# A change to a kernel

A Trainium2 kernel in Tile. Each change is traced through the code before it is run; then its result is given, and at the end why.

## The inputs

From the reference program:

~~~python
D_MODEL = 1024
BATCH = 1
SEQ = 256
DEPTH = 1
GRID_W = 64
CTX_LEN = 256
GLA_HEADS = 4
GLA_DK = 64
GLA_DV = 128
GLA_WIDTH = GLA_HEADS * GLA_DV
GATE_RANK = 16
GATE_NORMALIZER = 16.0
CHUNK = 64
POOL_WINDOWS = (2, 4, 8, 16)
POOL_GROUP = 128
POOL_WIDTH = POOL_GROUP * len(POOL_WINDOWS)
MIX_WIDTH = GLA_WIDTH + POOL_WIDTH
Q_COLS = GLA_HEADS * GLA_DK
K_COLS = GLA_HEADS * GLA_DK
V_COLS = GLA_WIDTH
G_COLS = GLA_WIDTH
A_COLS = 2 * GATE_RANK
P_COLS = POOL_WIDTH
OFF_K = Q_COLS
OFF_V = OFF_K + K_COLS
OFF_G = OFF_V + V_COLS
OFF_A = OFF_G + G_COLS
OFF_P = OFF_A + A_COLS
IN_COLS = OFF_P + P_COLS
N_GROUPS = 4
EXPERTS_PER_GROUP = 8
N_EXPERTS = N_GROUPS * EXPERTS_PER_GROUP
TOP_K_INNER = 2
D_EXPERT = 256
EPS = 1e-6
Q_BLOCK = 128
ROPE_THETA = 10000.0
GN_EPS = 1e-5
NEG_BIG = -1e30
A_HEADS = 8
A_HEAD_DIM = 64
IDX_HEADS = 8
IDX_DIM = 64
TOPK_MAX = 256
A_WIDTH = A_HEADS * A_HEAD_DIM
R_HEADS = 4
R_QK_DIM = 128
R_V_DIM = 256
R_WIDTH = R_HEADS * R_V_DIM
D_FF = 2816
def setup_inputs(seed=0):
    out = dict(first_inputs(seed))
    for name, value in second_inputs(seed + 1).items():
        if name != "x":
            out[name + "_2"] = value
    return out
def setup_inputs(seed=0):
    import zlib
    import numpy as np
    out = dict(_drawn_inputs(seed))
    spreads = {}
    factors = {'gla_norm_g': 2.784,
     'pool_scale': 3.337,
     'ffn1_norm_2': 4.737,
     'mix_norm_2': 2.789,
     'ret_gn_2': 6.997,
     'ffn2_norm_2': 5.49,
     'ple_norm_2': 8.0}
    for name, (base, spread) in spreads.items():
        noise = np.random.default_rng([zlib.crc32(name.encode()), seed]).standard_normal(out[name].shape)
        drawn = base * np.exp(spread * noise) if base else spread * noise
        out[name] = __import__('jax').numpy.asarray(drawn.astype(out[name].dtype))
    for name, factor in factors.items():
        out[name] = (out[name] * factor).astype(out[name].dtype)
    return out
~~~

## The kernel

This version passes the check below. Parts that the changes do not touch are left out, as marked.

~~~python
from contextlib import ExitStack, contextmanager
import numpy as np
import concourse.bass as bass
import concourse.tile as tile
from concourse import mybir
from concourse._compat import with_exitstack
F32 = mybir.dt.float32
F32R = mybir.dt.float32r
I32 = mybir.dt.int32
BF16 = mybir.dt.bfloat16
AF = mybir.ActivationFunctionType
ALU = mybir.AluOpType
AX = mybir.AxisListType
PSUM = bass.MemoryType.PSUM
P = 128
D = 1024
KD = 8
NE = 32
NU = 11
CAP = 32
NEG = -1e30
GONE = -3e38
TWO_PI_A = 6.28125
TWO_PI_B = float(np.float32(2 * np.pi - 6.28125))
TWO_PI_C = float(2 * np.pi - 6.28125 - float(np.float32(2 * np.pi - 6.28125)))
PI_SAFE = 3.1415925
def shape_constants():
    k = np.arange(P)[:, None]
    m = np.arange(P)[None, :]
    same = (k // 64) == (m // 64)
    blocks = [
# ... lines 32 to 34 left out
        np.concatenate([k // 64 == m[:, 0:32], k // 64 == m[:, 0:32] - 2, np.tile(np.arange(1, 33)[None, :], (P, 1)),
# ... lines 36 to 42 left out
    ]
    cst = np.stack(blocks, 1).astype(np.float32).reshape(P, -1)
    def window(n, w):
        lo = w // 2
        hi = w - 1 - lo
        i = np.arange(n)
        a, b = np.clip(i - lo, 0, n), np.clip(i + hi + 1, 0, n)
        mat = (i[None, :] >= a[:, None]) & (i[None, :] < b[:, None])
        return mat / (b - a)[:, None]
# ... lines 52 to 71 left out
def body(ctx: ExitStack, tc: tile.TileContext, I, out, dbg=None):
    nc = tc.nc
    mm = nc.tensor.matmul
    V, S, G = nc.vector, nc.scalar, nc.gpsimd
    cp = ctx.enter_context(tc.tile_pool(name="cp", bufs=1))
    xp = ctx.enter_context(tc.tile_pool(name="xp", bufs=1))
    gp4 = ctx.enter_context(tc.tile_pool(name="gp4", bufs=10))
    gp2 = ctx.enter_context(tc.tile_pool(name="gp2", bufs=7))
    gp1 = ctx.enter_context(tc.tile_pool(name="gp1", bufs=6))
    sp = ctx.enter_context(tc.tile_pool(name="sp", bufs=2))
    psa = ctx.enter_context(tc.tile_pool(name="psa", bufs=4, space=PSUM))
    psb = ctx.enter_context(tc.tile_pool(name="psb", bufs=4, space=PSUM))
    ends = {"left": ctx.enter_context(ExitStack()), "right": ctx.enter_context(ExitStack())}
    kinds, turn_of = {}, {}
    SHAPES = {"g4": ([P, 1024], F32), "raw": ([P, 2048], F32), "hi": ([P, 1024], F32R), "lo": ([P, 1024], F32R), "mw": ([P, 3, 2 * D], F32)}
    def weight_pools(side, *pools):
        ends[side].close()
        for kind in SHAPES:
            kinds[kind] = [x for x in kinds.get(kind, []) if x[0] != side]
            turn_of[kind] = 0
        for kind, bufs in pools:
            name = f"{kind}{side[0]}{sum(x[0] == side for x in kinds[kind])}"
            pool = ends[side].enter_context(tc.tile_pool(name=name, bufs=bufs, side=side, reuse_waits="tile"))
            kinds[kind] += [(side, pool)] * bufs
    def weight(kind, name=None, dt=None):
        of = kinds[kind]
        pool = of[turn_of[kind] % len(of)][1]
        turn_of[kind] += 1
        shape, dt0 = SHAPES[kind]
        return pool.tile(shape, dt or dt0, tag=kind, name=name or kind)
    def t4x(name, dt=F32):
        return weight("g4", name, dt)
    weight_pools("left", ("raw", 3), ("hi", 4), ("lo", 4), ("g4", 4))
    weight_pools("right", ("raw", 2), ("hi", 2), ("lo", 2))
    def acc():
        return psa.tile([P, 512], F32, tag="acc", name="acc")
    def bank():
        return psb.tile([P, 512], F32, tag="mm", name="mm")
    def small(n, name, bufs=2, dt=F32):
        return sp.tile([P, n], dt, tag=name, name=name, bufs=bufs)
    def t4(name, dt=F32):
        return gp4.tile([P, 1024], dt, tag="g4", name=name)
    def t2(name, dt=F32):
        return gp2.tile([P, 512], dt, tag="g2", name=name)
    def t1(name, dt=F32):
        return gp1.tile([P, 256], dt, tag="g1", name=name)
    def blocks(name, n, dt=F32, x=0):
        tiles = [(t4x if i < x else t4)(f"{name}{i}", dt).rearrange("p (a b) -> p a b", b=256) for i in range((n + 3) // 4)]
        return [tiles[k // 4][:, k % 4, :] for k in range(n)], tiles
    def blocks2(name, n, x=0):
        tiles = [(t4x if i < x else t4)(f"{name}{i}", F32R).rearrange("p (a i b) -> p a i b", a=2, i=2) for i in range(n // 2)]
        return [tiles[k // 2][:, k % 2] for k in range(n)]
    def show(name, ap):
        if dbg is not None and name in dbg:
            nc.sync.dma_start(dbg[name], ap)
    def v2(ap):
        return ap.rearrange("p (a b) -> p a b", a=2)
    def v4(ap):
        return ap.rearrange("p (a b) -> p a b", a=4)
    def load(src, a, b):
        t = weight("raw")
        v = t[:, : a * b].rearrange("p (a b) -> p a b", a=a)
        asked[:] = [nc.sync.dma_start(v, src)]
        return v
# ... lines 136 to 138 left out
    def after(instructions):
        with ExitStack() as order:
            for i in instructions:
                order.enter_context(tc.issue_after(i.ins))
            yield
    def split(raw):
        a, b = raw.shape[1], raw.shape[2]
        hi = weight("hi")
        lo = weight("lo")
        h = hi[:, : a * b].rearrange("p (a b) -> p a b", a=a)
        l = lo[:, : a * b].rearrange("p (a b) -> p a b", a=a)
        with after(behind):
            split_act(h, l, raw)
        return h, l
    def kxn(w, k0, nk, c0, n):
        return load(w[k0 * P:(k0 + nk) * P, c0:c0 + n].rearrange("(k p) f -> p k f", p=P), nk, n)
    def split_act(hi, lo, src):
        S.copy(hi, src)
        return V.tensor_tensor(lo, src, hi.bitcast(F32), op=ALU.subtract)
    newton = []
    def rsqrt(ss, n, scale, eps, name, ss2=None):
# ... lines 160 to 162 left out
        if ss2 is not None:
            if eps:
                V.tensor_scalar(v, ss, ss2, eps / scale, op0=ALU.add, op1=ALU.add)
            else:
                V.tensor_tensor(v, ss, ss2, op=ALU.add)
        elif eps:
            V.tensor_scalar(v, ss, eps / scale, None, op0=ALU.add)
        else:
            v = ss
        bits = 0x5F3759DF - float(np.log2(-f0)) * 2.0 ** 23 - 2.0 ** 31
        V.tensor_scalar(z.bitcast(I32), v.bitcast(I32), -0.5, bits, op0=ALU.mult, op1=ALU.add)
        for f in (f0, f1):
            if n == 1:
                V.tensor_scalar(t, z, v, z, op0=ALU.mult, op1=ALU.mult)
            else:
                V.tensor_tensor(t, z, v, op=ALU.mult)
                V.tensor_tensor(t, t, z, op=ALU.mult)
            if f == f0:
                V.scalar_tensor_tensor(t, t, 10.0 / 3.0 / (f * f), t, op0=ALU.subtract, op1=ALU.mult)
                V.scalar_tensor_tensor(z, t, 5.0 / f ** 4, z, op0=ALU.add, op1=ALU.mult)
            else:
                newton[:] = [V.scalar_tensor_tensor(z, t, 3.0 / (f * f), z, op0=ALU.subtract, op1=ALU.mult)]
        return z
    def rms(xt):
        ss = small(2, "rmsss", 4)
        junk = gp2.tile([P, 1024], BF16, tag="g2", name="junk")
        for i in range(2):
            c = slice(i * 512, (i + 1) * 512)
            S.activation(junk[:, c], xt[:, c], AF.Square, accum_out=ss[:, i:i + 1])
        return rsqrt(ss[:, 0:1], 1, 1.0 / D, 1e-6, "rms", ss[:, 1:2])
    def row_bcast(dst, row, n):
        nc.sync.dma_start(dst, bass.AP(tensor=row.tensor, offset=row.offset, ap=[[0, P], [1, n]]))
        return dst
    cst = cp.tile([P, 4, P], F32, name="cst")
# ... lines 197 to 199 left out
    LF, LB, SF, SB, AFW = (tri[:, i * P:(i + 1) * P] for i in range(5))
# ... lines 201 to 207 left out
    g2T = cp.tile([P, KD], F32, name="g2T")
    nc.scalar.dma_start(g2T.rearrange("p (b k) -> p b k", k=4), I["norm2_g"][0].rearrange("(b p k) -> p b k", p=P, k=4))
    xres = xp.tile([P, 2, D], F32, name="xres")
    xT2 = xp.tile([P, KD, 2, 256], F32R, name="xT2")
    xTh, xTl = xT2[:, :, 0, :], xT2[:, :, 1, :]
    cstr = cp.tile([P, 3, P], F32R, name="cstr")
    identr, onesr, strictr = (cstr[:, i, :] for i in range(3))
    CI = cp.tile([P, 2, 32], F32R, name="CI")
    vT = cp.tile([P, 36], F32, name="vT")
    sT = cp.tile([P, KD, 32], F32, name="sT")
# ... lines 218 to 227 left out
    def tok_mm(pa, lhs, w, c0, n, starts, stops, kh, skip=(0, 0)):
        raw = kxn(w, 4 * kh, 4, c0, n)
        for k2 in range(2):
            hi, lo = split(raw[:, 2 * k2:2 * k2 + 2, :])
            for s, (h_, l_) in enumerate(lhs):
                for t in range(2):
                    c = slice(t * P, (t + 1) * P)
                    for kk in range(2):
                        k = 4 * kh + 2 * k2 + kk
                        o, z = pa[s][t][:, skip[s]:n], slice(skip[s], n)
                        mm(o, h_[k][:, c], hi[:, kk, z], start=k == starts, stop=False)
                        mm(o, l_[k][:, c], hi[:, kk, z], start=False, stop=False)
                        mm(o, h_[k][:, c], lo[:, kk, z], start=False, stop=k == stops)
    def tok_panel(lhs, w, c0, n, skip=(0, 0), between=None):
        pa = [(acc(), acc()) for _ in lhs]
        for kh in range(2):
            tok_mm(pa, lhs, w, c0, n, 0, KD - 1, kh, skip)
            if between:
                between()
        return pa
    def col_block(raw, x2, nk):
        hi, lo = split(raw)
        pb = bank()
        for k in range(nk):
            mm(pb, hi[:, k, :], x2[k], start=k == 0, stop=False, skip_group_check=True)
        for k in range(nk):
            mm(pb[:, 0:256], lo[:, k, :], x2[k][:, 0:256], start=False, stop=k == nk - 1, skip_group_check=True)
        return pb
    def halves(dst, pb):
        S.copy(dst, pb[:, 256:512])
        V.tensor_tensor(dst, dst, pb[:, 0:256], op=ALU.add)
    ended = []
    def down(w, nk, hh, hl, order=None, between=None):
        pa = [[acc() for _ in range(2)] for _ in range(2)]
        order = order or list(range(0, nk, 2))
        seq = [k + kk for k in order for kk in range(2)]
        def step(k, t, hi, lo, ns=(0, 1)):
            c = slice(t * P, (t + 1) * P)
            for n in ns:
                mm(pa[t][n], hh[k][:, c], hi[:, 0, n * 512:(n + 1) * 512], start=k == seq[0], stop=False)
            for n in ns:
                mm(pa[t][n], hl[k][:, c], hi[:, 0, n * 512:(n + 1) * 512], start=False, stop=False)
            for n in ns:
                last = mm(pa[t][n], hh[k][:, c], lo[:, 0, n * 512:(n + 1) * 512], start=False, stop=k == seq[-1])
            return last
        late = []
        for k0 in order:
            if between and k0 == order[len(order) // 2]:
                between()
            raw = kxn(w, k0, 2, 0, D)
            for kk in range(2):
                parts = split(raw[:, kk:kk + 1, :])
                step(k0 + kk, 0, *parts)
                if k0 + kk in seq[-4:]:
                    late.append((k0 + kk, parts))
                else:
                    step(k0 + kk, 1, *parts)
        for n in range(2):
            for k, parts in late:
                ended[:] = [step(k, 1, *parts, ns=(n,))]
        return pa
    def ffn_pair(wg, wu, c0, hh, hl, k0):
        rg, ru = kxn(wg, 0, 8, c0[0], 256), kxn(wu, 0, 8, c0[1], 256)
        for m in range(2):
            sg, su = t1("ffsg"), t1("ffsu")
            for dst, raw in ((sg, rg), (su, ru)):
                halves(dst, col_block(raw[:, :, m * P:(m + 1) * P], xT2_, KD))
            S.activation(sg, sg, AF.Silu)
            V.tensor_tensor(sg, sg, su, op=ALU.mult)
            split_act(hh[k0 + m], hl[k0 + m], sg)
    xTh_ = [xTh[:, k, :] for k in range(KD)]
    xTl_ = [xTl[:, k, :] for k in range(KD)]
    xT2_ = [xT2[:, k].rearrange("p i c -> p (i c)") for k in range(KD)]
    b12 = t2("b12")[:12, :]
    def ada_load(k, c0, nk, n):
        return kxn(I["w_ada"][0], k, nk, c0, n)
    w_ada0 = [kxn(I["w_ada"][0], k, 1, 0, 2048) for k in range(3)]
    nc.sync.dma_start(b12, I["b_ada"][0].rearrange("(j n) -> j n", n=512))
    cin = [t4x("cin"), t4x("cin")]
    for t in range(2):
        nc.sync.dma_start(cin[t], I["ctx"][0, t * P:(t + 1) * P, :])
        nc.sync.dma_start(xres[:, t, :], I["x"][0, t * P:(t + 1) * P, :])
    def ada_row(pa, w, k, nch):
        for j in range(nch):
            mm(pa[32 * j:32 * j + 32, :], sT[:, k, :], w[:, 512 * j:512 * j + 512], start=k == 0, stop=False)
    def ada_end(pa, j0, nch):
        for j in range(nch):
            sel = ident[:12, j0 + j:j0 + j + 1].to_broadcast([12, 32])
            mm(pa[32 * j:32 * j + 32, :], sel, b12, start=False, stop=True)
        row = t2("modrow")
        S.copy(row[:32 * nch, :], pa[:32 * nch, :])
        return row
    def ada_wide(j):
        part = t4x("ada")
        G.memset(part, 0.0)
        nc.sync.dma_start(part[0:1, :], I["b_ada"][0:1, j * D:(j + 1) * D])
        return part
    def ada_step(part, j, k2):
        w = load(I["w_ada"][0, 2 * k2 * P:(2 * k2 + 2) * P, j * D:(j + 1) * D].rearrange("(k p) f -> p k f", p=P), 2, D)
        for kk in range(2):
            V.scalar_tensor_tensor(part, w[:, kk, :], sT[:, 2 * k2 + kk, 0:1], part, op0=ALU.mult, op1=ALU.add)
    def spread(part, add=None, mul=None):
        for n in range(2):
            c = slice(n * 512, (n + 1) * 512)
            pb = bank()
            mm(pb, ones, part[:, c], start=True, stop=True)
            if mul is None:
                S.copy(part[:, c], pb)
            else:
                V.scalar_tensor_tensor(part[:, c], pb, add, mul[:, c], op0=ALU.add, op1=ALU.mult)
    wa = t1("wa").rearrange("p (k f) -> p k f", f=32)
    wd = t2("wd")[:65, :]
    V.memset(wd, 0.0)
    def norm_T(src, name):
        xn = [t4("xn"), t4("xn")]
        dst, tiles = blocks(name, KD)
        rr = [rms(src[t]) for t in range(2)]
        for t in range(2):
# ... lines 346 to 358 left out
    for k in range(KD):
        w = w_ada0.pop(0) if w_ada0 else kxn(I["w_ada"][0], k, 1, 0, 2048)
        ada_row(pa, w[:, 0, :], k, 4)
    row = ada_end(pa, 0, 4)
# ... lines 363 to 366 left out
    nc.sync.dma_start(wd[64:65, :], I["b_decay"][0:1].rearrange("o d k -> o (d k)"))
    tri0 = weight("raw")[:, 0:640]
    nc.sync.dma_start(tri0, I["cst"][:, 512:])
    V.tensor_copy(tri, tri0)
# ... lines 371 to 373 left out
    modT = cp.tile([P, 4, 4, 2], F32, name="modT")
    V.tensor_copy(modT, pt.rearrange("p (s j c) -> p j s c", s=4, c=32)[:, :, :, 0:2])
    modT = modT.rearrange("p j s v -> p (j s) v")
    gaT = cp.tile([P, KD, 2], F32, name="gaT")
    V.tensor_scalar(gaT, modT[:, 8:16, :], 1.0, None, op0=ALU.add)
    V.tensor_tensor(gaT, gaT, g1T[:, :, None].to_broadcast([P, KD, 2]), op=ALU.mult)
    cTh, cTht = blocks("cTh", KD, F32R)
    cTl, cTlt = blocks("cTl", KD, F32R)
    for src, tiles, v, hs, ls in ((cT, cTt, 1, cTht, cTlt),
                                  (xT, xTt, 0, [xTh[:, 0:4, :], xTh[:, 4:8, :]], [xTl[:, 0:4, :], xTl[:, 4:8, :]])):
# ... lines 384 to 393 left out
    def gate_load():
        return [kxn(I["w_ada"][0], 4 * (k2 % 2) + 2 * (k2 // 2), 2, 5 * D, D) for k2 in range(4)]
    grow = cp.tile([P, 512], F32, name="grow")
    def gate_moe(ws_):
# ... lines 398 to 409 left out
        S.copy(grow, pa)
    wah = weight("hi", "wah")[:, :512].rearrange("p (k f) -> p k f", k=KD)
    split_act(wah[:, :, 0:32], wah[:, :, 32:64], wa)
    aT = {}
    for s, (h_, l_) in (("c", cL), ("x", xL)):
        pb = bank()
        for k in range(KD):
            for w, x in ((wah, h_[k]), (wah[:, :, 0:32], l_[k]))[::1 if k == 0 else -1]:
                mm(pb[:w.shape[2], :256], w[:, k, :], x, start=k == 0 and x is h_[0], stop=k == KD - 1 and x is h_[k])
        t = t1("aT" + s)[:65, :]
# ... lines 420 to 444 left out
    def sums(o, terms):
        n = 2 * len(terms)
        for i, (mask, x, c) in enumerate((m, x, c) for m, both, c in terms for x in both):
            mm(o, mask, x[:, c], start=i == 0, stop=i == n - 1)
# ... lines 449 to 451 left out
    def ada_some(n=None):
        for _ in range(next(ada_share) if n is None else n):
            if steps:
                j, k2 = steps.pop(0)
                if k2 == 0:
                    wide[j] = ada_wide(j)
                ada_step(wide[j], j, k2)
# ... lines 459 to 473 left out
    F_, B_ = slice(0, 256), slice(256, 512)
    for t in range(2):
        pb = bank()
        if t == 0:
            sums(pb[:, F_], [(AFW, lac[0], F_), (onesr, lac[1], F_)])
            sums(pb[:, B_], [(strictr, lac[0], B_)])
        else:
            sums(pb[:, F_], [(AFW, lac[1], F_)])
            sums(pb[:, B_], [(strictr, lac[1], B_), (onesr, lac[0], B_)])
# ... lines 483 to 492 left out
    for d in range(2):
        n0 = 0 if d == 0 else 3
        V.tensor_copy(stt[d][:, n0], v2(pb[:, d * 256:(d + 1) * 256]))
    eb, enb, est = (t4(n).rearrange("p (t d c) -> p t d c", t=2, d=2) for n in ("eb", "enb", "est"))
    dec = cp.tile([P, 2, 2, 4], F32, name="dec")
# ... lines 498 to 530 left out
    for d in range(2):
        for n in ((0, 1, 2) if d == 0 else (3, 2, 1)):
            r = slice((n % 2) * 64, (n % 2) * 64 + 64)
            pb = bank()
            for h in range(4):
                mm(pb[(h % 2) * 64:(h % 2) * 64 + 64, (h // 2) * P:(h // 2 + 1) * P],
                   est[r, n // 2, d, h * 64:(h + 1) * 64], v_[r, n // 2, h * P:(h + 1) * P],
                   start=True, stop=True)
            nn = n + 1 if d == 0 else n - 1
            for p2 in range(2):
                V.scalar_tensor_tensor(stt[d][:, nn, p2], stt[d][:, n, p2], dec[:, d, p2, n:n + 1],
                                       pb[:, p2 * P:(p2 + 1) * P], op0=ALU.mult, op1=ALU.add)
    sc = [[None, None], [None, None]]
    for t in range(2):
# ... lines 545 to 557 left out
        V.tensor_tensor(sc[t][0], sc[t][0], sc[t][1], op=ALU.add)
    catT, catt = blocks("catT", KD)
    cah, caht = blocks("cah", KD, F32R)
    cal, calt = blocks("cal", KD, F32R)
    pp = tok_panel((xL,), w_in, 1568, 512, (0, 0), ada_some)
    p_ = v2(t4("p_"))
# ... lines 564 to 586 left out
    def unit_load(src, e, pieces=1):
        t = weight("mw")
        n = 2 * D // pieces
        for c in range(0, 2 * D, n):
            nc.sync.dma_start(t[:, :len(e), c:c + n], src[:, :, c:c + n])
        return t
    def unit_loads(u, some=3):
        e = experts[u]
        a, b = e[0], e[-1] + 1
        for h in range(2):
            if h < some and (u, h) not in wi:
                wi[u, h] = unit_load(I["w_expert_in"][0, a:b, 512 * h:512 * h + 512, :].rearrange(
                    "e (p k) f -> p e (k f)", k=4), e, 4 if u == NU - 1 and h == 1 else 1)
        if some > 2 and u not in wo:
            wo[u] = unit_load(I["w_expert_out"][0, a:b].rearrange("e (p k) f -> p e (k f)", k=2), e)
    def channels(k):
        return slice(512 * (k // 4) + k % 4, 512 * (k // 4) + 512, 4)
# ... lines 604 to 640 left out
    for t in range(2):
# ... lines 642 to 655 left out
        orr.append(rsqrt(ss, 4, 1.0 / P, 1e-6, "orm"))
    weight_pools("right")
    prjw = ctx.enter_context(tc.tile_pool(name="prj", bufs=1, side="right", reuse_waits="tile")).tile(
        [P, 2, D], F32, tag="prj", name="prj")
    weight_pools("right", ("mw", 1))
    nc.sync.dma_start(prjw, I["w_ple_proj_2"][0].rearrange("(k p) f -> p k f", p=P))
    pin = v2(t2("pin"))
    nc.sync.dma_start(pin, I["p_2"][0, 0].rearrange("(t p) d -> p t d", p=P))
    pg = tok_panel((xL,), w_in, 1024, 512, (0, 0), ada_some)
    def ahead():
        columns()
        with after(asked):
            unit_loads(0, 1)
# ... lines 669 to 691 left out
    def embed(t, n):
        pprj[t, n] = acc()
        for k in range(2):
            mm(pprj[t, n], pinT[:, k, t * P:(t + 1) * P], prjw[:, k, n * 512:(n + 1) * 512], start=k == 0, stop=k == 1)
# ... lines 696 to 715 left out
    def logits(t):
        pl = bank()
        for k in range(KD):
            last = mm(pl[:, 0:40], x1T[t][:, k, :], wr[:, k, :], start=k == 0, stop=k == KD - 1)
        V.scalar_tensor_tensor(lg40[:, t, :], pl[:, 0:40], rr[t], base, op0=ALU.mult, op1=ALU.add)
        return last
    def gather_parts(t, hs=(0, 1)):
        for h in hs:
            c = slice(512 * h, 512 * h + 512)
            src = xres[:, t, c].rearrange("p (c k) -> p k c", k=4)
            S.activation(v4(xrh[:, t, c]), src, AF.Copy, scale=rr[t])
            V.scalar_tensor_tensor(v4(xrl[:, t, c]), src, rr[t], v4(xrh[:, t, c]).bitcast(F32), op0=ALU.mult,
                                   op1=ALU.subtract)
# ... lines 729 to 736 left out
    def gate_spread(row):
        for n in range(2):
            pb = bank()
            mm(pb, gsel[:, n:n + 1].to_broadcast([P, P]), row, start=True, stop=True)
            S.copy(gtm[:, n * 512:(n + 1) * 512], pb)
# ... lines 742 to 746 left out
    show("x1", xres)
    weight_pools("left", ("mw", 1), ("mw", 2))
    turn_of["mw"] = len(wi)
    for u in range(2):
        unit_loads(u)
    places, xgs = {}, {}
    def place(b):
# ... lines 754 to 757 left out
        s4 = slot4.rearrange("p t u i -> p t (u i)")[:, :, 8 * b:8 * b + n]
        for t in ((0, 1) if b == 0 else (slice(0, 2),)):
            shape = [P, n, 32] if b == 0 else [P, 2, n, 32]
            last = V.tensor_tensor(p4[:, t], (iota[:, None, :] if b == 0 else iota[:, None, None, :]).to_broadcast(shape),
                            s4[:, t, :, None].to_broadcast(shape), op=ALU.is_equal)
        places[b] = p4.rearrange("p t e s -> p t (e s)")
# ... lines 764 to 779 left out
    no, gm8, _ = tops(lg4, 1, "tg", (ALU.is_le, NEG))
# ... lines 781 to 796 left out
    slot = small(66, "slot", 1).rearrange("p (t f) -> p t f", t=2)
# ... lines 798 to 812 left out
    with after([placed]):
# ... lines 814 to 831 left out
        gate3 = cp.tile([P, 2, 33], F32, name="gate3")
# ... lines 833 to 863 left out
    def beyond():
        over = nc.values_load(mosti[0:1, 0:1], min_val=0, max_val=256)
        with tc.If(over > 0):
            go = small(64, "go", 1).rearrange("p (t f) -> p t f", t=2)
            V.tensor_tensor(go, slot[:, :, 0:32], limit[:, None, 0:32].to_broadcast([P, 2, 32]), op=ALU.is_gt)
            V.tensor_tensor(go, go, gates, op=ALU.mult)
            h2T, _ = blocks("h2T", KD)
            for k in range(KD):
                pb = bank()
# ... lines 873 to 908 left out
    def gather_mm(b, k2, pb, i, ts=(0, 1)):
        w = places[b].shape[2]
        for kk in range(2):
            k = 2 * k2 + kk
            for t in ts:
                mm(pb[:, kk * 256:kk * 256 + w], (xrh, xrl)[i][:, t, k * P:(k + 1) * P], places[b][:, t, :],
                   start=i == 0 and t == 0 and kk == 0, stop=i == 1 and t == 1, skip_group_check=True)
# ... lines 916 to 942 left out
    def tiles_of(q, w, c0):
        w = w[:, :, c0:c0 + 512]
        if q == NU - 1:
            return [w[:, 0], w[:, 0], w[:, 1], w[:, 1]]
        i = nc.s_assert_within((owner >> (2 * q)) & 3, 0, 2, skip_runtime_bounds_check_because=
                               "at most one of a unit's two bits is set: its second or its third expert is the owner")
        return [w[:, bass.ds(i, 1)]] + [w[:, i] for i in range(3)]
    def in_proj(st_, q, kh):
        if kh == 0:
            st_["hp"] = bank()
        for k2 in range(4):
            k = 4 * kh + k2
            for i, w in enumerate(tiles_of(q, wi[q, k // 4], (k % 4) * 512)):
                c = 128 * (q % 2) + 32 * i
                mm(st_["hp"][32 * i:32 * i + 32, :], xgs[q // 2][k // 4][:, k % 4, c:c + 32], w,
                   start=k == 0, stop=k == KD - 1, skip_group_check=True)
    def act(st_):
        sg = t1("esg")
        S.activation(sg, st_["hp"][:, 0:256], AF.Silu)
        V.scalar_tensor_tensor(sg, sg, st_["gs"], st_["hp"][:, 256:512], op0=ALU.mult, op1=ALU.mult)
        st_["sg"] = sg
    def turn(st_):
        tp = bank()
        for k in range(2):
            nc.tensor.transpose(tp[:, k * P:(k + 1) * P], st_["sg"][:, k:256:2], ident)
        st_["z"] = v2(t1("z"))
        V.tensor_copy(st_["z"], v2(tp[:, 0:256]))
    def out_proj(st_, q):
        oo = [bank(), bank()]
        for n in range(2):
            for k in range(2):
                for i, w in enumerate(tiles_of(q, wo[q], k * D + n * 512)):
                    r = slice(32 * i, 32 * i + 32)
                    mm(oo[n][r, :], st_["z"][:, k, r], w, start=k == 0, stop=k == 1, skip_group_check=True)
        st_["oo"] = oo
    def scatter(st_, q):
        oh, ol = t4("oh", F32R), t4("ol", F32R)
        for n in range(2):
            c = slice(n * 512, (n + 1) * 512)
            og_ = t2("og")
            V.tensor_tensor(og_, st_["oo"][n], gtm[:, c], op=ALU.mult)
            last = split_act(oh[:, c], ol[:, c], og_)
        for t in range(2):
            bk = st_["back"][:, t * P:(t + 1) * P]
            for n in range(2):
                c = slice(n * 512, (n + 1) * 512)
                mm(y[t][n], bk, oh[:, c], start=q == 0, stop=False)
                mm(y[t][n], bk, ol[:, c], start=False, stop=q == NU - 1)
        return last
    NB = (NU + 1) // 2
# ... lines 993 to 1007 left out
        if q % 2 == 0 and q // 2 + 1 < NB:
            place(q // 2 + 1)
        with tc.manual_schedule(engines={mybir.EngineType.PE}):
            if q == 0:
                gather(0, 2, pbs[2])
            in_proj(cur, q, 0)
            if q == 0:
                gather(0, 3, pbs[3])
            if q > 1:
                cur["gs"], cur["back"] = way_back(q)
            in_proj(cur, q, 1)
            if not cur.get("gs"):
                cur["gs"], cur["back"] = way_back(q)
            if q == 0:
                embed(1, 1)
            act(cur)
        if q == 0:
            for t in range(2):
                for n in range(2):
                    S.activation(prjw[:, t, n * 512:(n + 1) * 512], pprj[t, n], AF.Copy, scale=0.5)
            y += [(acc(), acc()), (acc(), acc())]
            prev = cur
            continue
        if q == 1:
            with tc.manual_schedule(engines={mybir.EngineType.PE}):
                gather(1, 0)
                turn(prev)
                gather(1, 1)
                out_proj(prev, 0)
        with tc.manual_schedule(engines={mybir.EngineType.PE}):
            scatter(prev, q - 1)
        if q == 5:
            beyond()
        with tc.manual_schedule(engines={mybir.EngineType.PE}):
            if q // 2 + 1 < NB:
                gather(q // 2 + 1, 2 * (q % 2))
            turn(cur)
            if q // 2 + 1 < NB:
                gather(q // 2 + 1, 2 * (q % 2) + 1)
            out_proj(cur, q)
        if q == 6:
            for t in range(2):
                rh, rl = t4("rh", F32R), t4("rl", F32R)
                split_act(rh, rl, xres[:, t, :])
                for n in range(2):
                    c = slice(n * 512, (n + 1) * 512)
                    mm(y[t][n], identr, rh[:, c], start=False, stop=False)
                    mm(y[t][n], identr, rl[:, c], start=False, stop=False)
        prev = cur
    scattered = scatter(prev, NU - 1)
    weight_pools("right")
    weight_pools("left", ("raw", 4), ("hi", 6), ("lo", 6), ("g4", 4))
    def gain(row):
        return row_bcast(t4("gain"), row, D)
    def scaled(t, r, g):
        xn = t4("xn")
        for n in range(2):
            c = slice(n * 512, (n + 1) * 512)
            last = V.scalar_tensor_tensor(xn[:, c], xres[:, t, c], r, g[:, c], op0=ALU.mult, op1=ALU.mult)
        return xn, last
    def scaled_T(t, r, g, xn=None):
        xn = xn or scaled(t, r, g)[0]
        for n in range(2):
            pb = bank()
            for kk in range(4):
                k = 4 * n + kk
                nc.tensor.transpose(pb[:, kk * P:(kk + 1) * P], xn[:, k * P:(k + 1) * P], ident)
            c = (slice(None), slice(4 * n, 4 * n + 4), slice(t * P, (t + 1) * P))
            last = split_act(xTh[c], xTl[c], v4(pb))
        return last
    def by_tile(norm, raws, n, each=None):
        kn = 1024 // n
        pieces = [(i, r[:, k:k + kn, :]) for i, panels in enumerate(raws) for r in panels
                  for k in range(0, r.shape[1], kn)]
        parts, outs = [[] for _ in raws], [[None, None] for _ in raws]
        ahead = 2 if norm is None or len(norm) == 3 else 0
        def rest(a=ahead, b=None):
            for i, r in pieces[a:b]:
                parts[i].append(split(r))
        for i, r in pieces[:ahead]:
            parts[i].append(split(r))
        for t in range(2):
            if norm is None:
                if t == 0:
                    rest()
            elif t == 0:
                pre, scale, g = norm[:3]
                pre(0)
                behind[:] = [scaled_T(0, scale(0), g), pre(1)]
                r1 = scale(1)
                behind.extend(norm[3:] and norm[3])
                x1 = None
                if norm[3:]:
                    rest(0, 2)
                    x1, last = scaled(1, r1, g)
                    behind.append(last)
                    rest(2, 4)
                else:
                    rest()
            else:
                behind[:] = [scaled_T(1, r1, g, x1)]
            tk = slice(t * P, (t + 1) * P)
            for c in ((slice(0, n // 2), slice(n // 2, n)) if norm is None and t == 1 else (slice(0, n),)):
                for i in range(len(raws)):
                    outs[i][t] = acc()
                    for k in range(KD):
                        hi = parts[i][k // kn][0][:, k % kn, c]
                        mm(outs[i][t][:, c], xTh[:, k, tk], hi, start=k == 0, stop=False)
                        mm(outs[i][t][:, c], xTl[:, k, tk], hi, start=False, stop=False)
                later = norm is not None and len(norm) == 4
                for tt in () if later and t == 0 else (0, 1) if later else (t,):
                    tk = slice(tt * P, (tt + 1) * P)
                    for i in range(len(raws)):
                        for k in range(KD):
                            lo = parts[i][k // kn][1][:, k % kn, c]
                            mm(outs[i][tt][:, c], xTh[:, k, tk], lo, start=False, stop=k == KD - 1)
                    if each:
                        each(tt, [o[tt] for o in outs], c)
        return outs
    def residual_norm(pa, row):
        def pre(t):
            for n in range(2):
                c = slice(n * 512, (n + 1) * 512)
                last = V.scalar_tensor_tensor(xres[:, t, c], pa[t][n], 0.5, xres[:, t, c], op0=ALU.mult, op1=ALU.add)
            return last
        return pre, lambda t: rms(xres[:, t, :]), gain(row)
    def ffn(norm, wg, wu, wdn):
        hh, _ = blocks("hh", 22, F32R, 4)
        hl, _ = blocks("hl", 22, F32R)
        raws = [[kxn(w, 0, 8, 0, 256)] for w in (wg, wu)]
        sgs = [t1("ffsg"), t1("ffsg")]
        def each(t, o, c):
            S.activation(sgs[t], o[0][:, 0:256], AF.Silu)
            V.tensor_tensor(sgs[t], sgs[t], o[1][:, 0:256], op=ALU.mult)
        def finish(t):
            pt = bank()
            for m in range(2):
                nc.tensor.transpose(pt[:, m * P:(m + 1) * P], sgs[t][:, m * P:(m + 1) * P], ident)
            for m in range(2):
                tk = slice(t * P, (t + 1) * P)
                split_act(hh[m][:, tk], hl[m][:, tk], pt[:, m * P:(m + 1) * P])
        by_tile(norm, raws, 256, each)
        finish(0)
        for j in range(1, 11):
            ffn_pair(wg, wu, (256 * j, 256 * j), hh, hl, 2 * j)
            if j == 1:
                finish(1)
        return down(wdn, 22, hh, hl)
    g_next = gain(I["ffn1_norm_2"][0])
    s1 = [small(2, "x2s1") for _ in range(2)]
    s2 = [small(2, "x2s2") for _ in range(2)]
    squares = []
    def in_turn(engine, f, *args, **kw):
        with after(turns.setdefault(engine, [])):
            turns[engine] = [f(*args, **kw)]
    turns = {"v": [scattered]}
    def pre_x2(t):
        if t:
            return turns["v"][0]
        junk = gp2.tile([P, 1024], BF16, tag="g2", name="junk")
        def square(src, dst):
            in_turn("s", S.activation, junk[:, 0:512], src, AF.Square, accum_out=dst)
        V.tensor_tensor(xres[:, 0, 0:512], y[0][0], fng[:, 0:512], op=ALU.mult)
        for t, n in ((1, 0), (0, 1), (1, 1)):
            c = slice(n * 512, (n + 1) * 512)
            in_turn("v", V.tensor_tensor, xres[:, t, c], y[t][n], fng[:, c], op=ALU.mult)
        for t in range(2):
            for n in range(2):
                c = slice(n * 512, (n + 1) * 512)
                square(y[t][n], s1[t][:, n:n + 1])
                square(xres[:, t, c], s2[t][:, n:n + 1])
        squares.extend(turns["s"])
        return turns["v"][0]
    def scale_x2(t):
        w = small(1, "x2w")
        V.tensor_scalar(w, s1[t][:, 0:1], s1[t][:, 1:2], 1e-6, op0=ALU.add, op1=ALU.mult)
        V.tensor_scalar(w, w, s2[t][:, 0:1], 1e-12 * D, op0=ALU.add, op1=ALU.add)
        return rsqrt(s2[t][:, 1:2], 1, 1.0 / D, 0.0, "rms", w)
    pa = ffn((pre_x2, scale_x2, g_next, squares), I["ffn1_w_gate_2"][0], I["ffn1_w_up_2"][0], I["ffn1_w_down_2"][0])
# ... lines 1187 to 1192 left out
    posi = cp.tile([P, 2], I32, name="posi")
    nc.sync.dma_start(posi, I["positions_2"][0].rearrange("(t p) -> p t", p=P))
    inv = cp.tile([P, 96], F32, name="inv")
    row_bcast(inv, I["invfreq"], 96)
    posf = cp.tile([P, 2], F32, name="posf")
# ... lines 1198 to 1200 left out
    sin = cp.tile([P, 2, 96], F32, name="sin")
    cos = cp.tile([P, 2, 96], F32, name="cos")
# ... lines 1203 to 1220 left out
    def rope(dst, src, t, heads, half):
        o = 0 if half == 32 else 32
        cb = cos[:, t, None, None, o:o + half].to_broadcast([P, heads, 2, half])
        sb = sin[:, t, None, o:o + half].to_broadcast([P, heads, half])
# ... lines 1225 to 1235 left out
    def rope_T(dst, pa, heads, half):
        for t in range(2):
            raw, rot = t2("zq"), t2("zr")
            S.copy(raw, pa[t])
            rope(rot, raw, t, heads, half)
            pb = bank()
            for u in range(4):
                nc.tensor.transpose(pb[:, u * P:(u + 1) * P], rot[:, u * P:(u + 1) * P], ident)
            S.copy(dst[:, :, t * P:(t + 1) * P], v4(pb))
    iqT, aqT = v4(t4("iqT")), v4(t4("aqT"))
    ikT = cp.tile([P, 256], F32, name="ikT")
    akT = cp.tile([P, 256], F32, name="akT")
    av = cp.tile([P, 2, 64], F32, name="av")
    iw = cp.tile([P, 2, 8], F32, name="iw")
    rope_T(iqT, pq, 8, 32)
    wn = weight("raw").rearrange("p (k f) -> p k f", k=KD)
    for i, c0 in enumerate((512, 1152)):
        nc.sync.dma_start(wn[:, :, i * P:(i + 1) * P], w2i[:, c0:c0 + P].rearrange("(k p) f -> p k f", p=P))
    wns = [split(wn[:, 4 * i:4 * i + 4, :]) for i in range(2)]
    for t in range(2):
        pb = acc()
        tk = slice(t * P, (t + 1) * P)
        for k in range(KD):
            wh, wl = (w[:, k % 4, :] for w in wns[k // 4])
            mm(pb[:, 0:256], xTh_[k][:, tk], wh, start=k == 0, stop=False)
            mm(pb[:, 0:256], xTl_[k][:, tk], wh, start=False, stop=False)
            mm(pb[:, 0:256], xTh_[k][:, tk], wl, start=False, stop=k == KD - 1)
        nar = t1("nar")
        S.copy(nar[:, :200], pb[:, 0:200])
        V.tensor_copy(av[:, t, :], nar[:, 64:128])
        V.tensor_scalar(iw[:, t, :], nar[:, 192:200], float(8.0 ** -0.5 * 64.0 ** -0.5), None, op0=ALU.mult)
        kk2 = t1("kk2").rearrange("p (u r d) -> p u r d", u=2, r=2)
        for u, c in ((0, 128), (1, 0)):
            rope(kk2[:, u, 0, :], nar[:, c:c + 64], t, 1, 32)
            V.tensor_copy(kk2[:, u, 1, :], kk2[:, u, 0, :])
        pb2 = bank()
        for u in range(2):
            nc.tensor.transpose(pb2[:, u * P:(u + 1) * P], kk2[:, u].rearrange("p a b -> p (a b)"), ident)
        S.copy(ikT[:, tk], pb2[:, 0:P])
        S.copy(akT[:, tk], pb2[:, P:2 * P])
    bias = []
    for t in range(2):
        n = 128 * (t + 1)
        score = t1("score")
        for hp in range(4):
            for par in range(2):
                pb = bank()
                r = slice(64 * par, 64 * par + 64)
                mm(pb[:, :n], iqT[r, hp, t * P:(t + 1) * P], ikT[r, :n], start=True, stop=True)
                rel = t1("rel")
                S.activation(rel[:, :n], pb[:, :n], AF.Relu)
                h = 2 * hp + par
                if h == 0:
                    V.tensor_scalar(score[:, :n], rel[:, :n], iw[:, t, 0:1], None, op0=ALU.mult)
                else:
                    V.scalar_tensor_tensor(score[:, :n], rel[:, :n], iw[:, t, h:h + 1], score[:, :n],
                                           op0=ALU.mult, op1=ALU.add)
        V.memset(score[0:64, n - 64:n], NEG)
        work = t1("work")
        V.tensor_copy(work[:, :n], score[:, :n])
        for _ in range(8):
            m8 = small(8, "m8")
            V.max(m8, work[:, :n])
            V.match_replace(work[:, :n], m8, work[:, :n], GONE)
        b = grow[:, 256 * t:256 * t + 256]
        V.tensor_scalar(work[:, :n], work[:, :n], 0.9 * GONE, None, op0=ALU.is_lt)
        V.scalar_tensor_tensor(work[:, :n], score[:, :n], 0.5 * NEG, work[:, :n], op0=ALU.is_gt, op1=ALU.mult)
        V.tensor_scalar(b[:, :n], work[:, :n], -NEG, NEG, op0=ALU.mult, op1=ALU.add)
        bias.append(b)
        show(f"bias{t}", b[:, :n])
    rope_T(aqT, tok_panel((xL,), w2i, 0, 512)[0], 8, 32)
    pT = [(t4x if i < 4 else t4)("pT").rearrange("p (h k q) -> p h k q", h=2, k=2) for i in range(4)]
    for t in range(2):
        n = 128 * (t + 1)
        lgt = [v4(t4("lgt")), v4(t4("lgt"))]
        for hp in range(4):
            for par in range(2):
                pb = bank()
                r = slice(64 * par, 64 * par + 64)
                h = 2 * hp + par
                mm(pb[:, :n], aqT[r, hp, t * P:(t + 1) * P], akT[r, :n], start=True, stop=True)
                V.scalar_tensor_tensor(lgt[h // 4][:, h % 4, :n], pb[:, :n], 0.125, bias[t][:, :n],
                                       op0=ALU.mult, op1=ALU.add)
        mx, sm = small(8, "mx"), small(8, "smx")
        for i in range(2):
            V.tensor_reduce(mx[:, 4 * i:4 * i + 4], lgt[i][:, :, :n], axis=AX.X, op=ALU.max)
        V.tensor_scalar(mx, mx, -1.0, None, op0=ALU.mult)
        for h in range(8):
            l = lgt[h // 4][:, h % 4, :n]
            S.activation(l, l, AF.Exp, bias=mx[:, h:h + 1], accum_out=sm[:, h:h + 1])
        V.reciprocal(sm, sm)
        for h in range(8):
            l = lgt[h // 4][:, h % 4, :n]
            S.activation(l, l, AF.Copy, scale=sm[:, h:h + 1])
            pb = bank()
            for kt in range(t + 1):
                nc.tensor.transpose(pb[:, kt * P:(kt + 1) * P], l[:, kt * P:(kt + 1) * P], ident)
            S.copy(pT[h // 2][:, h % 2, :t + 1, t * P:(t + 1) * P],
                   pb[:, :n].rearrange("p (a b) -> p a b", a=t + 1))
    ya = blocks2("ya", 4)
    ya_ = [x.rearrange("p i c -> p (i c)") for x in ya]
    for hp in range(4):
        pb = bank()
        for par in range(2):
            o = pb[64 * par:64 * par + 64, :256]
            mm(o, av[:, 0, :], pT[hp][:, par, 0, :], start=True, stop=False, skip_group_check=True)
            mm(o[:, P:256], av[:, 1, :], pT[hp][:, par, 1, P:256], start=False, stop=True, skip_group_check=True)
        split_act(ya[hp][:, 0, :], ya[hp][:, 1, :], pb[:, :256])
    rqT, rkT = v4(t4("rqT")), v4(t4("rkT"))
    rope_T(rqT, tok_panel((xL,), w2i, 1224, 512)[0], 4, 64)
    rope_T(rkT, tok_panel((xL,), w2i, 1736, 512)[0], 4, 64)
    rv = [t4("rv"), t4("rv")]
    for n in range(2):
        pa = tok_panel((xL,), w2i, 2248 + 512 * n, 512)[0]
        for t in range(2):
            S.copy(rv[t][:, 512 * n:512 * n + 512], pa[t])
    dmat = load(I["retmat"].rearrange("p (a b) -> p a b", b=256), 8, 256)
    yn = [t4("yn"), t4("yn")]
    rss = {}
    def retain_scores(h):
        rs = rss[h] = v2(t2("rs"))
        for jt in range(2):
            pb = bank()
            c = slice(jt * P, 256)
            mm(pb[:, c], rkT[:, h, jt * P:(jt + 1) * P], rqT[:, h, c], start=True, stop=True)
            V.tensor_tensor(rs[:, jt, c], pb[:, c], dmat[:, 4 * jt + h, c], op=ALU.mult)
    def retain(h):
        rs = rss[h]
        pb = bank()
        for it in range(2):
            o = pb[:, it * 256:(it + 1) * 256]
            for jt in range(it + 1):
                mm(o, rs[:, jt, it * P:(it + 1) * P], rv[jt][:, h * 256:(h + 1) * 256], start=jt == 0, stop=jt == it)
        mv = small(4, "mv").rearrange("p (t x) -> p t x", t=2)
        for it in range(2):
            bs = small(6, "bs")
            V.bn_stats(bs, pb[:, it * 256:(it + 1) * 256])
            V.bn_aggr(mv[:, it, :], bs)
        r = rsqrt(mv[:, :, 1], 2, 1.0, 1e-5, "gn")
        for it in range(2):
            V.tensor_scalar(yn[it][:, h * 256:(h + 1) * 256], pb[:, it * 256:(it + 1) * 256],
                            mv[:, it, 0:1], r[:, it:it + 1], op0=ALU.subtract, op1=ALU.mult)
    def col_pair(w, c0, nk, x2):
        raw = kxn(w, 0, nk, c0, 256)
        cpr = v2(t2("cpr"))
        for m in range(2):
            halves(cpr[:, m, :], col_block(raw[:, :, m * P:(m + 1) * P], x2, nk))
        return cpr
    def pair(tiles, k2):
        return tiles[k2 // 2][:, 2 * (k2 % 2):2 * (k2 % 2) + 2, :]
    yr = blocks2("yr", KD, 4)
    yr_ = [x.rearrange("p i c -> p (i c)") for x in yr]
    retain_scores(0)
    retain(0)
    for k2 in range(4):
        if k2 < 3:
            retain_scores(k2 + 1)
        pg_ = col_pair(w2i, 3272 + 256 * k2, KD, xT2_)
        sgr = v2(t2("sgr"))
        S.activation(sgr, pg_, AF.Silu)
        if k2 < 3:
            retain(k2 + 1)
        pb = bank()
        for m in range(2):
            k = 2 * k2 + m
            for t in range(2):
                nc.tensor.transpose(pb[:, m * 256 + t * P:m * 256 + (t + 1) * P], yn[t][:, k * P:(k + 1) * P], ident)
            V.scalar_tensor_tensor(sgr[:, m, :], pb[:, m * 256:(m + 1) * 256], rgnT[:, k:k + 1],
                                   sgr[:, m, :], op0=ALU.mult, op1=ALU.mult)
        for m in range(2):
            split_act(yr[2 * k2 + m][:, 0, :], yr[2 * k2 + m][:, 1, :], sgr[:, m, :])
    def half_tanh(dst, src):
        S.activation(dst, src, AF.Tanh, scale=0.5)
    sga, sgat = blocks("sga", KD)
    sgb, sgbt = blocks("sgb", KD)
    for k2 in range(4):
        half_tanh(pair(sgat, k2), col_pair(w2i, 4296 + 256 * k2, KD, xT2_))
    for k2 in range(4):
        half_tanh(pair(sgbt, k2), col_pair(w2i, 5320 + 256 * k2, KD, xT2_))
    mgh, mght = blocks("mgh", KD, F32R)
    mgl, mglt = blocks("mgl", KD, F32R)
    for k2 in range(4):
        g = pair(sgat, k2)
        V.scalar_tensor_tensor(g, g, 1.0, col_pair(I["w_branch_a_2"][0], 256 * k2, 4, ya_),
                               op0=ALU.add, op1=ALU.mult)
    for k2 in range(4):
        g, a = pair(sgbt, k2), pair(sgat, k2)
        V.scalar_tensor_tensor(g, g, 1.0, col_pair(I["w_branch_b_2"][0], 256 * k2, KD, yr_),
                               op0=ALU.add, op1=ALU.mult)
        V.tensor_tensor(g, g, a, op=ALU.add)
        split_act(pair(mght, k2), pair(mglt, k2), g)
    norm = residual_norm(down(I["w_out_2"][0], 8, mgh, mgl), I["ffn2_norm_2"][0])
    pa = ffn(norm, I["ffn2_w_gate_2"][0], I["ffn2_w_up_2"][0], I["ffn2_w_down_2"][0])
    show("x4", xres)
    pre, scale, g_next = residual_norm(pa, I["ple_norm_2"][0])
    pres = [pre(0)]
    r0 = scale(0)
    pres.append(pre(1))
    r1 = scale(1)
    prj = [prjw[:, t, :] for t in range(2)]
    show("x5", xres)
    fg = row_bcast(t4x("fg"), I["final_norm_2"], D)
    gt = [t4x("gt"), t4("gt")]
    fss = small(6, "fss", 1).rearrange("p (t n) -> p t n", t=2)
    junk = gp2.tile([P, 1024], BF16, tag="g2", name="junk")
    def gated(t, ps, a, b, i):
        c = slice(a, b)
        half_tanh(gt[t][:, c], ps)
        V.scalar_tensor_tensor(gt[t][:, c], gt[t][:, c], 1.0, prj[t][:, c], op0=ALU.add, op1=ALU.mult)
        last = V.tensor_tensor(xres[:, t, c], xres[:, t, c], gt[t][:, c], op=ALU.add)
        S.activation(junk[:, c], xres[:, t, c], AF.Square, accum_out=fss[:, t, i:i + 1])
        return last
    pg0 = by_tile((lambda t: pres[t], lambda t: (r0, r1)[t], g_next), [[kxn(I["w_ple_gate_2"][0], 4 * kh, 4, 0, 512) for kh in range(2)]], 512)[0]
    for t in range(2):
        gated(t, pg0[t], 0, 512, 0)
    part, rs = [None, None], [None, None]
    def finish(t, o, c):
        for i in range(c.start // 256, c.stop // 256):
            last = gated(t, o[0][:, 256 * i:256 * i + 256], 512 + 256 * i, 768 + 256 * i, 1 + i)
            if i == 0:
                part[t] = small(1, "fs1")
                V.tensor_tensor(part[t], fss[:, t, 0:1], fss[:, t, 1:2], op=ALU.add)
        if c.stop < 512:
            return
        rs[t] = rsqrt(part[t], 1, 1.0 / D, 1e-6, "rms", fss[:, t, 2:3])
        if t == 0:
            end(0, slice(0, 512))
        else:
            xg = t2("xfg")
            V.tensor_tensor(xg, xres[:, 1, 0:512], fg[:, 0:512], op=ALU.mult)
            S.activation(gt[1][:, 0:512], xg, AF.Copy, scale=rs[1])
            with after([last]):
                end(0, slice(512, 1024))
            end(1, slice(512, 768))
            nc.sync.dma_start(out[0, P:, 0:512], gt[1][:, 0:512])
            end(1, slice(768, 1024))
    def end(t, c):
        V.scalar_tensor_tensor(gt[t][:, c], xres[:, t, c], rs[t], fg[:, c], op0=ALU.mult, op1=ALU.mult)
        nc.sync.dma_start(out[0, t * P:(t + 1) * P, c], gt[t][:, c])
    by_tile(None, [[kxn(I["w_ple_gate_2"][0], 4 * kh, 4, 512, 512) for kh in range(2)]], 512, finish)
_INS = [
    "x", "c", "ctx", "c_ctx", "w_ada", "b_ada", "norm1_g", "w_in", "w_decay", "b_decay", "gla_norm_g", "w_pool",
    "pool_scale", "w_out", "norm2_g", "w_router_group", "w_router_expert", "w_expert_in", "w_expert_out",
    "final_norm_g", "p_2", "positions_2", "ffn1_norm_2", "ffn1_w_gate_2", "ffn1_w_up_2", "ffn1_w_down_2",
    "mix_norm_2", "w_in_2", "ret_gn_2", "w_branch_a_2", "w_branch_b_2", "w_out_2", "ffn2_norm_2",
    "ffn2_w_gate_2", "ffn2_w_up_2", "ffn2_w_down_2", "ple_norm_2", "w_ple_gate_2", "w_ple_proj_2", "final_norm_2",
]
def kernel(**inputs):
    import concourse.bacc as _bacc
    import concourse.tile as _tile
    from concourse import mybir as _mybir
    from concourse.bass_utils import run_bass_kernel_spmd as _run
    nc = _bacc.Bacc("TRN2", target_bir_lowering=False, num_devices=1)
    arrays, aps = {}, {}
    named = {n: np.ascontiguousarray(inputs[n]) for n in _INS}
    named.update(shape_constants())
    for name, a in named.items():
        arrays[f"in_{name}_dram"] = a
        aps[name] = nc.dram_tensor(f"in_{name}_dram", a.shape, _mybir.dt.from_np(a.dtype), kind="ExternalInput").ap()
    o = nc.dram_tensor("out_0_dram", (1, 256, 1024), _mybir.dt.float32, kind="ExternalOutput").ap()
# ... lines 1496 to 1500 left out
~~~

## The check

Each version is built for the chip and then run in the instruction-level simulator with its race detector on. The run must end, and the outputs must be finite and agree with the reference within bounds. A version can fail by a data race, a semaphore race, a deadlock, NaN or inf, wrong values, a read of memory that it has not written, or a refusal by the build. The simulator fills memory that was never written with NaN and refuses most reads of bytes that still belong to an earlier tile. Tile gives a tile its slot at its first write; tiles of one tag take their slots in the order in which the code first writes them, while other ready work may be reordered; a deadlock over slots is found when the kernel is built.

## Change 1, to the kernel above

~~~diff
--- before.py
+++ after.py
@@ -1056,7 +1056,7 @@
         prev = cur
     scattered = scatter(prev, NU - 1)
     weight_pools("right")
-    weight_pools("left", ("raw", 4), ("hi", 6), ("lo", 6), ("g4", 4))
+    weight_pools("left", ("raw", 5), ("hi", 6), ("lo", 6), ("g4", 2))
     def gain(row):
         return row_bcast(t4("gain"), row, D)
     def scaled(t, r, g):
~~~

### Trace

1. The diff has one hunk, the left-side pools opened after `scattered = scatter(prev, NU - 1)`. Pool `raw` goes from 4 to 5 slots of [P, 2048] F32; pool `g4` goes from 4 to 2 slots of [P, 1024] F32. `hi` and `lo` stay at 6 each. No PSUM bank, explicit semaphore, operand shape or index changes.

2. Space. Before: raw 4 x 8192 = 32768 B, hi 6 x 4096 = 24576, lo 24576, g4 4 x 4096 = 16384, in all 98304 B per partition. After: 40960 + 24576 + 24576 + 8192 = 98304 B. The total is identical, so the change adds no demand for room.

3. Does the fifth raw slot do harm? `load` takes `weight("raw")`, whose `pool = of[turn_of[kind] % len(of)][1]` always picks the one left pool, since `weight_pools("right")` was closed with nothing reopened. A fifth slot only lets a load start earlier; its slot holds bytes no other tile of the pool has. This hunk half is harmless.

4. Who uses the smaller `g4`? `t4x` calls `weight("g4", name, dt)`; `t4` uses `gp4`, a separate pool of 10. After the reopening, `gain` and `scaled` use `t4`. The first `t4x` users are in `ffn`: `hh, _ = blocks("hh", 22, F32R, 4)`. Inside `blocks`, (22 + 3) // 4 = 6 tiles, and `(t4x if i < x else t4)` with x = 4 sends hh0 to hh3 to the two-slot pool, hh4 and hh5 to `gp4`.

5. Lifetimes of hh0 to hh3. Tile hh0 holds k = 0..3, hh1 holds 4..7, hh2 holds 8..11, hh3 holds 12..15. The writer is `split_act(hh[k0 + m], hl[k0 + m], sg)` with `k0 = 2 * j`; `finish` writes k = 0 and 1. First trips: `finish(0)` gives hh0 a slot; j = 1 fills k = 2, 3. At j = 2, k = 4 gives hh1 the second slot; j = 3 fills 6, 7. At j = 4, k = 8 makes the first write of hh2, which needs a third slot. Only two exist.

6. When is hh0 released? Its readers are in `down`: `mm(pa[t][n], hh[k][:, c], hi[...])` and the matching `lo` product, for k = 0..3, which the code writes only after the loop `for j in range(1, 11)`. So hh2's first write waits for matmuls of `down`, and hh1 is read there as well.

7. Could the scheduler hoist those matmuls of `down` ahead of j = 4's write, since they need only hh[0], hl[0] and w_down? They also need `parts = split(raw[:, kk:kk + 1, :])`, which takes `hi` and `lo` slots. Tiles of one tag are first written in code order, so all splits of j = 4..10 come first: 7 pairs x 2 m x 2 panels = 28 `hi` tiles.

8. Can all 28 be first written while hh2 is stuck? Each m makes `sg, su = t1("ffsg"), t1("ffsu")`, tag `g1` with 6 slots. `su` frees after the multiply, but `sg` is read by the blocked `split_act`, whose `S.copy(hi, src)` writes hh2. Five m leave five `sg` held; the sixth `sg` takes the last slot and its `su` finds none. That is at most 11 col_blocks drained by `halves`. Four more can fill the four `psb` banks, and six more can sit in the six `hi` slots: 21 splits, short of 28.

9. Does the extra raw slot open a way round? With raws of j = 9 and j = 10 occupying four slots, a fifth could even hold the first panel of `down`. Its split is still behind the missing seven `hi` tiles, so the matmuls reading hh0 have no operand. The cycle is closed: hh2 waits for `down`, `down` waits for the splits of j = 10, those wait for banks and `g1` slots, which wait for `split_act` into hh2.

10. Later `t4x` users, such as `pT` with four tiles and `yr` with four, also exceed two slots, but they are met later. Omitted bodies such as `rope` and `way_back` do not bear on this chain.

11. Weighing: space is neutral and the raw growth is benign. The cut of `g4` to two leaves the first `ffn` with four simultaneously live hh tiles on two slots, on every schedule. The forecast is a slot deadlock, likely reported when the kernel is built, before any value is computed.

Verdict before the run: it deadlocks (chance of passing: 2 in 100).

### Result

The version deadlocked.

~~~text
DeadlockException: Deadlock detected!
Tile hh2_3329 (needed by I-3930, InstTensorCopy from kernel.py::156) is waiting for a slot of tag 'g4' of pool 'g4l0' (bufs=2); all of that tag's slots are held by hh0_3327, hh1_3328.
Tile ffsu_4149 (needed by I-4194, InstTensorCopy from kernel.py::257) is waiting for a slot of tag 'g1' of pool 'gp1' (bufs=6); all of that tag's slots are held by ffsg_3880, ffsg_3932, ffsg_3988, ffsg_4040, ffsg_4096, ffsg_4148.
Tile mm_4285 (needed by I-4286, InstMatmult from kernel.py::252) is waiting for a slot of tag 'mm' (without tag= or offset=, a tile's tag is its name) of pool 'psb' (bufs=4); all of that tag's slots are held by mm_4177, mm_4210, mm_4233, mm_4262.
Tile hi_4445 (needed by I-4447, InstTensorCopy from kernel.py::156) is waiting for a slot of tag 'hi' (without tag= or offset=, a tile's tag is its name) of pool 'hil0' (bufs=6); all of that tag's slots are held by hi_4281, hi_4314, hi_4337, hi_4366, hi_4389, hi_4422.
Tile raw_4670 (needed by I-4671, InstDMACopy from kernel.py::134) is waiting for a slot of tag 'raw' (without tag= or offset=, a tile's tag is its name) of pool 'rawl0' (bufs=5); all of that tag's slots are held by raw_4416, raw_4418, raw_4524, raw_4526, raw_4636.
If the tiles on a line above must be live at the same time, raise bufs= for their tag or give some of them another tag.
  line 1496, in kernel: with _tile.TileContext(nc) as tc:
~~~

## Trying a fix

Steps 5 to 9 found it: hh2_3329 waits in g4l0 (bufs=2) behind hh0_3327 and hh1_3328, with gp1, psb and hil0 full behind it. Four g4 slots are needed; one hi and one lo slot pay their 8192 B, keeping raw at 5.

~~~diff
--- before.py
+++ after.py
@@ -1057,5 +1057,5 @@
     scattered = scatter(prev, NU - 1)
     weight_pools("right")
-    weight_pools("left", ("raw", 5), ("hi", 6), ("lo", 6), ("g4", 2))
+    weight_pools("left", ("raw", 5), ("hi", 5), ("lo", 5), ("g4", 4))
     def gain(row):
         return row_bcast(t4("gain"), row, D)
~~~

hh0 to hh3 each get a slot, so the first ffn can reach `down`. Space is 40960 + 20480 + 20480 + 16384 = 98304 B, as before. The new risk is hi and lo at 5: printed code keeps at most four splits live, in `by_tile` and in `late` of `down`. Left-out lines 1187 to 1192 likely use `by_tile` with four pieces as well. `pT` and `yr` also need their four g4 slots and get them. A pass is expected. Chance of passing: 92 in 100.

The patched version passed the check.

The run confirms that four `g4` slots with five `hi` and five `lo` build and give right values; nothing was run on a chip. It cures the fault and writes no explicit ordering edge, though with one slot fewer a split waits for the last use of the one five before it in its tag. It keeps the fifth `raw` slot but gives up the cut of `g4` to 2, and one split of room ahead. The forecast guessed at lines 1187 to 1192; the pass shows only that they run with five. The same line also gives `pT` and `yr` their four slots.

## Why change 1 failed

The check states that a tile gets its slot at its first write and that one tag's tiles are first written in code order. A slot is free again only after its tile's last use. A tag with fewer slots than it has tiles live at once in code order builds only if a last use that is written later can be reached while the first write waits. `blocks("hh", 22, F32R, 4)` puts four such tiles in the left pool, and their readers stand in `down`, whose splits queue behind the 28 of the loop that cannot all be made. Before the change four slots protected these lines.

On a chip. The build stops while the instructions are being ordered, so no program exists and nothing reaches a chip.

The trace in hindsight. The forecast was right. Steps 5 to 9 decided it. Their count is borne out: 11 drained blocks, four banks and six `hi` slots give 21 splits of 28. Step 9's fifth raw also fits: five raws are held, four for j = 9 and 10 and one for `down`, with the next one waiting.

One slip is in step 8: "whose `S.copy(hi, src)` writes hh2" holds for k = 8 to 11 only; the fifth and sixth m are k = 12 and 13, which write hh3, queued behind hh2 in the tag. Step 10's `pT` and `yr` shortage was never reached in the failing version, and the patched version has four slots for them. No verdict step rested on left-out lines.

To carry over. When a change moves slots from one tag to another at equal total bytes, list every tile drawn from the shrunken tag and find the last reader of each. If more are live at once than slots remain, follow the blocked first write back to whether that reader can still be reached.
